# A change to a kernel

A Trainium2 kernel in raw Bass. Each change is traced through the code before it is run; then its result is given, and at the end why.

## The inputs

From the reference program:

~~~python
D_MODEL = 1024
BATCH = 1
SEQ = 1024
DEPTH = 1
DEC_BATCH = 1
DEC_SEQ = 32
PAST_LEN = 128
CHUNK = 64
D_POOL = 512
N_POOL_GROUPS = 4
POOL_GROUP = D_POOL // N_POOL_GROUPS
POOL_WINDOWS = (2, 4, 8, 16)
POOL_HIST = max(POOL_WINDOWS) - 1
D_CONV = 512
CONV_WIDTH = 31
CONV_HIST = CONV_WIDTH - 1
N_EXPERT_GROUPS = 4
EXPERTS_PER_GROUP = 8
TOP_K_INNER = 2
D_EXPERT = 256
IN_COLS = D_POOL + 2 * D_CONV + 2 * D_MODEL
RMS_EPS = 1e-6
LN_EPS = 1e-5
kernel_name = "gated_pool_conformer_hiermoe_stream"
_drawn_inputs = setup_inputs
def setup_inputs(seed: int = 0) -> dict:
    key = jax.random.key(seed)
    ks = jax.random.split(key, 24)
    n = lambda k, s, sc: jax.random.normal(k, s, jnp.float32) * sc
    G, E, F = N_EXPERT_GROUPS, EXPERTS_PER_GROUP, D_EXPERT
    return {
        'x_prompt': n(ks[0], (BATCH, SEQ, D_MODEL), 1.0),
        'x_sample': n(ks[1], (DEC_BATCH, DEC_SEQ, D_MODEL), 1.0),
        'state_pool': n(ks[2], (DEPTH, DEC_BATCH, POOL_HIST, D_POOL), 1.0),
        'state_conv': n(ks[3], (DEPTH, DEC_BATCH, CONV_HIST, D_CONV), 0.5),
        'g_mix': 1.0 + n(ks[4], (DEPTH, D_MODEL), 0.05),
        'w_in': n(ks[5], (DEPTH, D_MODEL, IN_COLS), D_MODEL ** -0.5),
        'w_pool_grp': n(ks[6], (DEPTH, N_POOL_GROUPS, POOL_GROUP, POOL_GROUP), POOL_GROUP ** -0.5),
        'pool_scale': 1.0 + n(ks[7], (DEPTH, D_POOL), 0.1),
        'w_pool_out': n(ks[8], (DEPTH, D_POOL, D_MODEL), D_POOL ** -0.5),
        'w_dw': n(ks[9], (DEPTH, CONV_WIDTH, D_CONV), CONV_WIDTH ** -0.5),
        'b_dw': n(ks[10], (DEPTH, D_CONV), 0.02),
        'ln_g': 1.0 + n(ks[11], (DEPTH, D_CONV), 0.05),
        'ln_b': n(ks[12], (DEPTH, D_CONV), 0.02),
        'w_conv_out': n(ks[13], (DEPTH, D_CONV, D_MODEL), D_CONV ** -0.5),
        'w_out': n(ks[14], (DEPTH, D_MODEL, D_MODEL), D_MODEL ** -0.5),
        'g_ffn': 1.0 + n(ks[15], (DEPTH, D_MODEL), 0.05),
        'w_rg': n(ks[16], (DEPTH, D_MODEL, G), D_MODEL ** -0.5),
        'b_rg': n(ks[17], (DEPTH, G), 0.01),
        'w_re': n(ks[18], (DEPTH, D_MODEL, G * E), D_MODEL ** -0.5),
        'b_re': n(ks[19], (DEPTH, G * E), 0.01),
        'w_gate': n(ks[20], (DEPTH, G, E, D_MODEL, F), D_MODEL ** -0.5),
        'w_up': n(ks[21], (DEPTH, G, E, D_MODEL, F), D_MODEL ** -0.5),
        'w_down': n(ks[22], (DEPTH, G, E, F, D_MODEL), F ** -0.5),
        'g_final': 1.0 + n(ks[23], (D_MODEL,), 0.05),
    }
def setup_inputs(seed=0):
    import zlib
    import numpy as np
    out = dict(_drawn_inputs(seed))
    spreads = {}
    factors = {'ln_b': 4.574, 'b_re': 3.455, 'b_rg': 5.94}
    for name, (base, spread) in spreads.items():
        noise = np.random.default_rng([zlib.crc32(name.encode()), seed]).standard_normal(out[name].shape)
        drawn = base * np.exp(spread * noise) if base else spread * noise
        out[name] = __import__('jax').numpy.asarray(drawn.astype(out[name].dtype))
    for name, factor in factors.items():
        out[name] = (out[name] * factor).astype(out[name].dtype)
    return out
~~~

## The kernel

This version passes the check below. Parts that the changes do not touch are left out, as marked.

~~~python
from contextlib import ExitStack
import concourse.bass as bass
from concourse import mybir
ACT = mybir.ActivationFunctionType
ALU = mybir.AluOpType
AX = mybir.AxisListType
F32 = mybir.dt.float32
F32R = mybir.dt.float32r
BF16 = mybir.dt.bfloat16
U32 = mybir.dt.uint32
I32 = mybir.dt.int32
P = 128
D = 1024
KD = D // P
SEQ = 1024
DEC = 32
LN_W = 272
T = SEQ + DEC
TILES = (T + P - 1) // P
LAST = T - (TILES - 1) * P
XS, XN = 4, 3
CH = T // 3
# ... lines 23 to 30 left out
VW = HIST + SEQ + HIST + DEC
CWID = SEQ + HIST + DEC
G = 4
E = 8
GE = G * E
F = 256
KF = F // P
# ... lines 38 to 44 stand in the diff
def build(nc, I, O):
    with ExitStack() as ctx:
        def sem(name):
            return ctx.enter_context(nc.semaphore(name))
        cursor = [16512]
        def region(nbytes):
            o = cursor[0]
# ... lines 52 to 54 left out
        def at(name, shape, dt, offset):
            return nc.alloc_sbuf_tensor_at(name, shape, dt, offset=offset)
# ... lines 57 to 61 left out
        HT = KD * T
        r_h = region((2 * HT + P - DEC) * 4)
        r_m = region(max(KD * T, TILES * D) * 4)
        r_uv = region(GR * (UW + VW) * 4)
        r_yp = region(2 * GR * T * 4)
        r_w = region(6 * KD * P * 4)
        r_s = region(2 * T * 4)
# ... lines 69 to 81 left out
        W_AT = [(r_w + s * 4096, r_w + 12288 + s * 4096) for s in range(3)] + [(r_x, r_s + 4096)]
# ... lines 83 to 92 left out
        diff = at("diff", [P, T], F32, r_win + 8704)
        assert 2 * UW * 4 <= 8704 and r_win + 8704 + T * 4 <= r_x
        d_hi = at("d_hi", [P, GR, T], F32R, r_yp)
        d_lo = at("d_lo", [P, GR, T], F32R, r_yp + GR * T * 4)
        y_hi = at("y_hi", [P, GR, T], F32R, r_yp)
        y_lo = at("y_lo", [P, GR, T], F32R, r_yp + GR * T * 4)
        a_hi = at("a_hi", [P, GR, T], F32R, r_uv + GR * UW * 4)
        a_lo = at("a_lo", [P, GR, CWID], F32R, r_uv)
        M = at("M", [P, KD, T], F32, r_m)
        x1 = at("x1", [P, TILES, D], F32, r_m)
        S = at("S", [P, 2, T], F32, r_s)
        r_v = r_uv + GR * UW * 4
        ln_sq = at("ln_sq", [P, GR, T], F32, r_v)[:, :, SEQ - LN_W:SEQ]
        ln_rstd = at("ln_rstd", [P, LN_W], F32, r_v + (GR * VW - LN_W) * 4)
        xr = at("xr", [P, 2, 512], F32, r_s)
        WO_AT = [[r_yp + q * 2 * T * 4 for q in range(4)], [r_uv + q * 8192 for q in range(4)]]
# ... lines 109 to 111 left out
        Gc = [at(f"Gc{j}", [P, T], F32, r_yp + (2 + j) * T * 4) for j in range(6)] + [S[:, 0, :], S[:, 1, :]]
        conv_out = at("conv_out", [32, 2, D_CONV], F32, r_s + T * 4)
# ... lines 114 to 119 left out
        eps_ln = small("eps_ln", [P, 1])
        sumsq = small("sumsq", [P, TILES])
        rstd = small("rstd", [P, TILES])
        eps_rms = small("eps_rms", [P, 1])
        h2 = at("h2", [P, 2, D], F32, r_w)
        h2T = at("h2T", [P, 2, KD, P], F32, r_w + 8192)
# ... lines 126 to 132 stand in the diff
            if start is not None:
                cur[0] = start
            n = 2 if dt is BF16 else 4
            for v in shape[1:]:
                n *= v
            o = cur[0]
            cur[0] += (n + 31) // 32 * 32
            return at(name, shape, dt, o)
        tri = const("tri", [P, P], start=r_wo)
        io_i = const("io_i", [P, GE], I32)
        io = const("io", [P, GE])
# ... lines 144 to 153 stand in the diff
        N9 = [P, TILES]
        gmax = const("gmax", N9, start=r_w + 8192)
        gmin = const("gmin", N9)
        zsum = const("zsum", N9)
        m1 = const("m1", N9)
# ... lines 159 to 179 stand in the diff
        wdn = [at(f"wdn{u}", [P, KF, D], F32, w_off[u] + 16384) for u in range(WB)]
        X = at("X", [P, 4, D], F32, r_h + 49152)
        Y = [at(f"Y{u}", [P, D], F32, o) for u, o in enumerate((r_uv + 24576, r_uv + 28672, r_s + 4352, r_wo))]
        XT = at("XT", [P, 2, KD, P], F32, r_yp + 24576)
        where = at("where", [P, 2, TILES, CAP], BF16, r_yp + 24576)
        sg = at("sg", [P, 2, KF, P], F32, r_w)
        AT_hi = at("AT_hi", [P, 2, KF, P], F32R, r_w + 2048)
        AT_lo = at("AT_lo", [P, 2, KF, P], F32R, r_w + 4096)
        AT = at("AT", [P, KF, P], F32, r_w + 6144)
        wdn_hi = [at("wdn_hi0", [P, D], F32R, r_w + 20480), at("wdn_hi1", [P, D], F32R, r_w + 12288)]
        wdn_lo = [at(f"wdn_lo{u}", [P, KF, D], F32R, w_off[u] + 16384) for u in range(WB)]
        yy = at("yy", [P, TILES, 2, D], F32, r_uv)
        assert r_uv + TILES * 2 * D * 4 <= r_w + 24576
        wts = const("wts", [P, TILES, 2], start=r_h + 65536)
        g_idx = const("g_idx", [P, GE])
        wrap = const("wrap", [P, GE])
        found = const("found", [P, GE])
        s_idx = const("s_idx", [P, GE])
        slot_f = const("slot_f", [P, CAP])
        g_now = const("g_now", [P, 4], U32)
        s_now = const("s_now", [P, WB], U32)
        np_i = const("np_i", [P, 1], I32)
        assert cur[0] <= r_m
        g_fin_b = at("g_fin_b", [P, D], F32, r_w + 16384)
        sq3 = at("sq3", [P, 2, D], F32, r_s)
        H2 = nc.dram_tensor("H2", (T, D), F32, kind="Internal").ap()
        YK = nc.dram_tensor("YK", (2 * T, D), F32, kind="Internal").ap()
        ps = ctx.enter_context(nc.psum_tensor("ps", [P, 8, 512], F32))
# ... lines 208 to 264 left out
        s_rc = sem("s_rc")
# ... lines 266 to 269 left out
        s_h2st = [sem("s_h2st0"), sem("s_h2st1")]
        s_h2T = sem("s_h2T")
        s_h2c = sem("s_h2c")
        s_lg = sem("s_lg")
        s_rt = sem("s_rt")
        s_ra = sem("s_ra")
# ... lines 276 to 281 stand in the diff
        s_prep = sem("s_prep")
        s_tx = sem("s_tx")
        s_xtA = sem("s_xtA")
        s_xtD = sem("s_xtD")
        s_gu = sem("s_gu")
        s_sg = sem("s_sg")
# ... lines 288 to 295 left out
        s_gc = sem("s_gc")
# ... lines 297 to 312 left out
        def x_rows(t):
            return (xp[t * P:(t + 1) * P, :], P) if t < TILES - 1 else (I["x_sample"][0], LAST)
        def wait(eng, s, v):
            if not isinstance(v, int) or v > 0:
# ... lines 317 to 326 left out
        def rounds(eng, one):
            one(0)
            eng.wait_ge(s_np, 1)
            n = eng.value_load(np_i[0:1, 0:1], min_val=1, max_val=PASSES)
# ... lines 331 to 398 left out
        BIAS, LN_G, LN_B, SCALE = 0, GR, 2 * GR, 3 * GR
        @block.sync
        def _(sp):
# ... lines 402 to 456 left out
            sp.dma_start(g_ffn_b[:], I["g_ffn"][0].partition_broadcast(P)).then_inc(s_rc, 16)
            sp.dma_start(w_r[:, :, 0:G], I["w_rg"][0].rearrange("(p c) g -> p c g", p=P)).then_inc(s_rc, 16)
            sp.dma_start(w_r[:, :, G:NR], I["w_re"][0].rearrange("(p c) g -> p c g", p=P)).then_inc(s_rc, 16)
            sp.dma_start(b_r[:, 0:G], I["b_rg"][0].partition_broadcast(P)).then_inc(s_rc, 16)
            sp.dma_start(b_r[:, G:NR], I["b_re"][0].partition_broadcast(P)).then_inc(s_rc, 16)
            def h2_store(t):
                n = P if t < TILES - 1 else LAST
                sp.wait_ge(s_h2, t + 1)
                sp.dma_start(H2[t * P:t * P + n, :], h2[0:n, t % 2, :]).then_inc(s_h2st[t % 2], 16)
            def store(i, t):
                n = P if t < TILES - 1 else LAST
# ... lines 468 to 473 left out
            def load(e, it, u, part=None):
                parts = ((gate_v, wgu[u][:, 0], s_gu), (up_v, wgu[u][:, 1], s_gu), (down_v, wdn[u][:], s_down))
                for src, dst, s_used in parts if part is None else parts[part:part + 1]:
                    if part is None:
                        wait(sp, s_used, it - WB + 1)
                    s1 = src[e] if isinstance(e, int) else src[bass.ds(e, 1)].rearrange("a p k f -> (a p) k f")
# ... lines 480 to 499 left out
            for part in (1, 2):
                load(WB - 1, 0, WB - 1, part)
# ... lines 502 to 505 left out
            sp.wait_ge(s_np, 1)
            n_pass = sp.value_load(np_i[0:1, 0:1], min_val=1, max_val=PASSES)
# ... lines 508 to 514 left out
            for t in TAIL:
                n = P if t < TILES - 1 else LAST
# ... lines 517 to 522 left out
        def _(pool):
            pool.memset(ident[:], 0.0).then_inc(s_zero, 1)
            pool.wait_ge(s_zero, 1)
            pool.affine_select(out=ident[:], in_=ident[:], compare_op=ALU.not_equal, fill=1.0,
                               base=0, pattern=[[-1, P]], channel_multiplier=1).then_inc(s_ident, 1)
# ... lines 528 to 534 left out
            done = [0]
            def link(op):
                done[0] += 1
                op.then_inc(s_tr, 1)
                pool.wait_ge(s_tr, done[0])
            pool.wait_ge(s_ylo, len(GRP))
            link(pool.memset(tri[:], 1.0))
# ... lines 542 to 557 stand in the diff
            pool.memset(X[:], 0.0).then_inc(s_ct, 1)
            pool.wait_ge(s_h2st[0], 16 * ((TILES + 1) // 2))
            pool.wait_ge(s_h2st[1], 16 * (TILES // 2))
            pool.wait_ge(s_ct, 1)
            g_bound = pool.alloc_register("g_bound")
            s_bound = pool.alloc_register("s_bound")
            def gather(p, i, u):
                pool.wait_ge(s_gc, p * GE + i * WB + u + 1)
                pool.reg_add(g_bound, pool.zero_reg, T - 1)
                pool.indirect_dma_start(out=X[0:CAP, u, :], out_offset=None, in_=H2,
                                        in_offset=bass.IndirectOffsetOnAxis(ap=g_now[0:CAP, u:u + 1], axis=0),
                                        bounds_check=g_bound, oob_is_err=False).then_inc(s_xg[u], 16)
            def scatter(p, i, u):
# ... lines 571 to 573 left out
                pool.reg_add(s_bound, pool.zero_reg, 2 * T - 1)
                pool.indirect_dma_start(out=YK, out_offset=bass.IndirectOffsetOnAxis(ap=s_now[0:CAP, u:u + 1], axis=0),
                                        in_=Y[u][0:CAP, :], in_offset=None,
# ... lines 577 to 592 left out
        def _(act):
            def h_hi_copy(t):
                n = P if t < TILES - 1 else LAST
                act.wait_ge(s_xT, t + 1)
                for q in range(2):
                    a = act.activation(h_hi[:, 4 * q:4 * q + 4, t * P:t * P + n], turned(t, q, n), ACT.Copy)
                a.then_inc(s_hhi, 1)
            def split_hi(m):
                s, K = slot_of(m), depth(m)
                act.wait_ge(s_w[s], 16 * load_count(m))
                act.activation(w_hi[s][:, 0:K], w_raw[s][:, 0:K], ACT.Copy).then_inc(s_whi, 1)
# ... lines 604 to 610 left out
            for t in range(TILES):
                n = P if t < TILES - 1 else LAST
# ... lines 613 to 618 left out
                act.activation(rstd[0:n, t:t + 1], sumsq[0:n, t:t + 1], ACT.Sqrt, scale=1.0 / D, bias=eps_rms[0:n, :]).then_inc(s_std, 1)
                if t == 6:
                    act.wait_ge(s_ident, 2)
                    grow(V, 0, 0, 0, HIST, ACT.Copy)
                if t == 8:
                    grow(U, GR - 1, 2, 0, PH, ACT.Copy)
                    grow(V, 0, 0, 1, HIST, ACT.Copy)
# ... lines 626 to 634 left out
            act.activation(grp_hi[:], grp_raw[:], ACT.Copy).then_inc(s_grphi, 1)
            grow(U, GR - 1, 2, 1, PH, ACT.Copy)
            grow(V, 0, 0, 2, HIST, ACT.Sigmoid)
            grow(U, GR - 1, 2, 2, PH, ACT.Copy)
            def diff_hi(n):
                g = GR - 1 - n
                act.wait_ge(s_diff, n + 1)
                act.activation(d_hi[:, g, :], diff[:], ACT.Copy).then_inc(s_dhi, 1)
            def group_hi(i):
                g, c = GRP[i]
                act.wait_ge(s_grp, i + 1)
                act.activation(y_hi[:, g, c * CH:(c + 1) * CH], ps[:, 6 + i % 2, 0:CH], ACT.Copy,
                               scale=vecs[:, SCALE + g:SCALE + g + 1]).then_inc(s_yhi, 1)
# ... lines 648 to 650 left out
            def evict(m, c):
# ... lines 652 to 654 left out
                elif kind == "u":
                    grow(U, j, m, c, PH, ACT.Copy)
# ... lines 657 to 676 left out
            def swish(p):
# ... lines 678 to 680 left out
                for g in range(GR):
                    for (x, y, n) in pieces:
                        op = act.activation(C[:, g, y:y + n], C[:, g, x:x + n], ACT.Silu,
                                            scale=vecs[:, LN_G + g:LN_G + g + 1], bias=vecs[:, LN_B + g:LN_B + g + 1])
                op.then_inc(s_silu, 1)
            def m_hi(j):
                act.wait_ge(s_madd, 3 * (j + 1))
                act.activation(h_hi[:, j, :], M[:, j, :], ACT.Copy).then_inc(s_mhi, 1)
            def wo_split_hi(h, q):
                act.wait_ge(s_wo[h][q], 16)
                act.activation(wo_hi[h][q][:], wo_raw[h][q][:], ACT.Copy).then_inc(s_wohi, 1)
# ... lines 692 to 737 left out
            for c in range(CHUNKS):
                act.wait_ge(s_madd, 3 * (KD - 1) + c + 1)
                act.activation(h_hi[:, KD - 1, c * CH:(c + 1) * CH], M[:, KD - 1, c * CH:(c + 1) * CH], ACT.Copy).then_inc(s_mhi, 1)
# ... lines 741 to 744 left out
            def h2_turned(t):
                n = P if t < TILES - 1 else LAST
                act.wait_ge(s_h2T, t + 1)
                wait(act, s_lg, t - 1)
                for q in range(2):
                    src = ps[:, 4 + q, :].rearrange("p (k t) -> p k t", k=4)[:, :, 0:n]
                    a = act.activation(h2T[:, t % 2, 4 * q:4 * q + 4, 0:n], src, ACT.Copy)
                a.then_inc(s_h2c, 1)
            for t in range(TILES):
                n = P if t < TILES - 1 else LAST
                act.wait_ge(s_res, TILES + t + 1)
                wait(act, s_sq2, t)
                act.activation(squares2[0:n, :], x1[0:n, t, :], ACT.Square, accum_out=sumsq[0:n, t:t + 1]).then_inc(s_sq2, 1)
                act.wait_ge(s_sq2, t + 1)
                act.activation(rstd[0:n, t:t + 1], sumsq[0:n, t:t + 1], ACT.Sqrt, scale=1.0 / D,
                               bias=eps_rms[0:n, :]).then_inc(s_std2, 1)
# ... lines 761 to 766 stand in the diff
            act.activation(ex[:], ex[:], ACT.Exp).then_inc(s_re, 1)
            def x_turned(it, b):
                act.wait_ge(s_tx, it + 1)
                wait(act, s_gu, it - 1)
                act.activation(XT[:, b, 0:4, 0:CAP], ps[:, 0, :].rearrange("p (c t) -> p c t", c=4)[:, :, 0:CAP], ACT.Copy).then_inc(s_xtA, 1)
            def y_out(it, u, uses):
                act.wait_ge(s_down, it + 1)
                wait(act, s_ys[u], 16 * uses)
                act.activation(Y[u][0:CAP, 0:512], ps[0:CAP, 4 + 2 * (u % 2), :], ACT.Copy).then_inc(s_yA, 1)
            def step(p, i, u):
# ... lines 777 to 780 left out
                act.activation(sg[:, b, :, 0:CAP], ps[:, 2 + b, 0:KF * CAP].rearrange("p (c t) -> p c t", c=KF), ACT.Silu).then_inc(s_sg, 1)
                if not (isinstance(i, int) and i == GE // WB - 1 and u == WB - 1):
                    x_turned(it + 1, 1 - b)
                if not (isinstance(i, int) and i == 0 and u == 0):
# ... lines 785 to 787 left out
                for c in range(KF):
                    op = act.activation(wdn_hi[c][:], wdn[u][:, c, :], ACT.Copy)
# ... lines 790 to 795 left out
            act.activation(den[:, 0:1], eps_rms[:], ACT.Sqrt)
            for i, t in enumerate(TAIL):
                n = P if t < TILES - 1 else LAST
# ... lines 799 to 802 left out
                act.activation(rstd[0:n, t:t + 1], sumsq[0:n, t:t + 1], ACT.Sqrt, scale=1.0 / D,
                               bias=eps_rms[0:n, :]).then_inc(s_fs, 1)
        @block.vector
        def _(dve):
            def h_lo_split(t):
                n = P if t < TILES - 1 else LAST
                dve.wait_ge(s_hhi, t + 1)
                for q in range(2):
                    d = dve.tensor_tensor(h_lo[:, 4 * q:4 * q + 4, t * P:t * P + n], turned(t, q, n),
                                          h_hi[:, 4 * q:4 * q + 4, t * P:t * P + n].bitcast(F32), ALU.subtract)
                d.then_inc(s_hlo, 1)
            def split_lo(m):
                s, K = slot_of(m), depth(m)
                dve.wait_ge(s_whi, m + 1)
                dve.tensor_tensor(w_lo[s][:, 0:K], w_raw[s][:, 0:K], w_hi[s][:, 0:K].bitcast(F32),
                                  ALU.subtract).then_inc(s_wlo, 1)
            dve.wait_ge(s_const, 16)
            for t in range(TILES):
                n = P if t < TILES - 1 else LAST
                dve.wait_ge(s_std, t + 1)
                dve.reciprocal(rstd[0:n, t:t + 1], rstd[0:n, t:t + 1]).then_inc(s_rstd, 1)
# ... lines 824 to 826 left out
                dve.scalar_tensor_tensor(out=xn[0:n, t % XN, :], in0=xs[0:n, t % XS, :], scalar=rstd[0:n, t:t + 1],
                                         in1=g_mix_b[0:n, :], op0=ALU.mult, op1=ALU.mult).then_inc(s_xn, 1)
# ... lines 829 to 836 left out
            dve.tensor_tensor(grp_lo[:], grp_raw[:], grp_hi[:].bitcast(F32), ALU.subtract).then_inc(s_grplo, 1)
            def glu(m, c):
# ... lines 839 to 844 left out
                for (a, pos, w) in runs(c, HIST):
                    op = dve.tensor_tensor(V[:, j, pos:pos + w], V[:, j, pos:pos + w], ps[:, bank_of(m, c), a:a + w], ALU.mult)
# ... lines 847 to 863 left out
            def taps(count):
                for _ in range(count):
# ... lines 866 to 869 left out
                    if k == 0:
                        dve.wait_ge(s_evD, EV_D[(AT_PANEL[("ga", g)], 2)])
                        op = dve.tensor_scalar(C[:, g, :], V[:, g, 0:CWID], w_dw[:, g, 0:1], vecs[:, BIAS + g:BIAS + g + 1],
                                               ALU.mult, ALU.add)
                    else:
                        dve.wait_ge(s_conv, last_tap[g])
                        op = dve.scalar_tensor_tensor(out=C[:, g, :], in0=V[:, g, k:k + CWID], scalar=w_dw[:, g, k:k + 1],
                                                      in1=C[:, g, :], op0=ALU.mult, op1=ALU.add)
# ... lines 878 to 882 left out
            def link(op):
                pooled[0] += 1
                op.then_inc(s_pool, 1)
                dve.wait_ge(s_pool, pooled[0])
            def pool_group(m):
# ... lines 888 to 891 left out
                for k in range(g + 1):
                    lag, lo = 1 << k, (2 << k) - 1
                    link(dve.tensor_tensor(win[:, k % 2, lo:UW], src[:, lo:UW], src[:, lo - lag:UW - lag], ALU.add))
                    src = win[:, k % 2, :]
                dve.tensor_tensor(diff[:, 0:w - 1], src[:, PH:PH + w - 1], inv_cnt[:, 0:w - 1], ALU.mult).then_inc(s_pool, 1)
                pooled[0] += 1
                dve.scalar_tensor_tensor(out=diff[:, w - 1:SEQ], in0=src[:, PH + w - 1:PH + SEQ], scalar=1.0 / w,
                                         in1=U[:, g, PH + w - 1:PH + SEQ], op0=ALU.mult, op1=ALU.subtract)
                dve.wait_ge(s_pool, pooled[0])
                dve.tensor_tensor(diff[:, 0:w - 1], diff[:, 0:w - 1], U[:, g, PH:PH + w - 1], ALU.subtract)
                dve.scalar_tensor_tensor(out=diff[:, SEQ:T], in0=src[:, UW - DEC:UW], scalar=1.0 / w,
                                         in1=U[:, g, UW - DEC:UW], op0=ALU.mult, op1=ALU.subtract).then_inc(s_diff, 1)
            def diff_lo(n):
# ... lines 905 to 907 left out
                dve.tensor_tensor(d_lo[:, g, :], diff[:], d_hi[:, g, :].bitcast(F32), ALU.subtract).then_inc(s_dlo, 1)
            def group_lo(i):
                g, c = GRP[i]
                dve.wait_ge(s_yhi, i + 1)
                dve.scalar_tensor_tensor(out=y_lo[:, g, c * CH:(c + 1) * CH], in0=ps[:, 6 + i % 2, 0:CH],
                                         scalar=vecs[:, SCALE + g:SCALE + g + 1],
                                         in1=y_hi[:, g, c * CH:(c + 1) * CH].bitcast(F32),
                                         op0=ALU.mult, op1=ALU.subtract).then_inc(s_ylo, 1)
            def gated(m):
# ... lines 917 to 921 left out
                for c in range(CHUNKS):
                    dve.wait_ge(s_evA, EV_A[(AT_PANEL[("gp", j)], c)])
                    dve.wait_ge(s_mm, mm_count(m, c))
                    dve.tensor_tensor(M[:, j, c * CH:(c + 1) * CH], S[:, j % 2, c * CH:(c + 1) * CH],
                                      ps[:, bank_of(m, c), 0:CH], ALU.mult).then_inc(s_evD, 1)
            def merged(m):
                j = PANELS[m][1]
                for c in range(CHUNKS):
# ... lines 930 to 932 left out
                    dve.tensor_tensor(gc, gc, ps[:, bank_of(m, c), 0:CH], ALU.mult).then_inc(s_evD, 1)
                for c in range(CHUNKS):
                    mc = M[:, j, c * CH:(c + 1) * CH]
                    dve.wait_ge(s_evD, EV_D[(m, c)])
                    dve.tensor_tensor(mc, mc, Gc[j][:, c * CH:(c + 1) * CH], ALU.add).then_inc(s_madd, 1)
            def m_lo(j):
                dve.wait_ge(s_mhi, j + 1)
                dve.tensor_tensor(h_lo[:, j, :], M[:, j, :], h_hi[:, j, :].bitcast(F32), ALU.subtract).then_inc(s_mlo, 1)
            def wo_split_lo(h, q):
                dve.wait_ge(s_wohi, 4 * h + q + 1)
                dve.tensor_tensor(wo_lo[h][q][:], wo_raw[h][q][:], wo_hi[h][q][:].bitcast(F32), ALU.subtract).then_inc(s_wolo, 1)
            def wide(ap, w):
                return ap.unsqueeze(1).to_broadcast((P, GR, w))
            def ln_centre(p):
                a, w = LN_PIECES[p]
                dve.wait_ge(s_mean, p + 1)
                dve.tensor_tensor(C[:, :, a:a + w], C[:, :, a:a + w], wide(ps[:, 6, 0:w], w), ALU.subtract).then_inc(s_cen, 1)
            def ln_scale(p):
                a, w = LN_PIECES[p]
                dve.wait_ge(s_lstd, p + 1)
                dve.reciprocal(ln_rstd[:, 0:w], ln_rstd[:, 0:w]).then_inc(s_lrec, 1)
                dve.wait_ge(s_lrec, p + 1)
                dve.tensor_tensor(C[:, :, a:a + w], C[:, :, a:a + w], wide(ln_rstd[:, 0:w], w), ALU.mult).then_inc(s_norm, 1)
            def swish_split(p):
                a, w = LN_PIECES[p]
                e = min(a + w, T)
# ... lines 959 to 961 left out
                dve.tensor_tensor(a_lo[:, :, a:e], C[:, :, a:e], a_hi[:, :, a:e].bitcast(F32), ALU.subtract).then_inc(s_alo, 1)
# ... lines 963 to 1041 left out
            for c in range(CHUNKS):
                dve.wait_ge(s_mhi, KD + c)
                dve.tensor_tensor(h_lo[:, KD - 1, c * CH:(c + 1) * CH], M[:, KD - 1, c * CH:(c + 1) * CH],
                                  h_hi[:, KD - 1, c * CH:(c + 1) * CH].bitcast(F32), ALU.subtract).then_inc(s_mlo, 1)
            def h2_tile(t):
                n = P if t < TILES - 1 else LAST
                dve.wait_ge(s_std2, t + 1)
                dve.reciprocal(rstd[0:n, t:t + 1], rstd[0:n, t:t + 1]).then_inc(s_rs2, 1)
                dve.wait_ge(s_rs2, t + 1)
                if t == 0:
                    dve.wait_ge(s_rc, 16 * 5)
                wait(dve, s_h2T, t - 1)
                wait(dve, s_h2st[t % 2], 16 * (t // 2))
                dve.scalar_tensor_tensor(out=h2[0:n, t % 2, :].rearrange("r (c p) -> r p c", c=KD),
                                         in0=x1[0:n, t, :].rearrange("r (p c) -> r p c", c=KD), scalar=rstd[0:n, t:t + 1],
                                         in1=g_ffn_b[0:n, :].rearrange("r (p c) -> r p c", c=KD),
                                         op0=ALU.mult, op1=ALU.mult).then_inc(s_h2, 1)
            for n in range(2 * TILES):
                h, t = divmod(n, TILES)
                rows = P if t < TILES - 1 else LAST
                dve.wait_ge(s_o, n + 1)
                dve.wait_ge(s_xr[n % 2], 16 * (n // 2 + 1))
                dve.tensor_tensor(x1[0:rows, t, h * 512:(h + 1) * 512], xr[0:rows, n % 2, :], ps[0:rows, n % 4, :],
                                  ALU.add).then_inc(s_res, 1)
# ... lines 1066 to 1069 left out
            done = [0]
            def chain(op):
                done[0] += 1
                op.then_inc(s_rt, 1)
                dve.wait_ge(s_rt, done[0])
            def b3(ap, n):
# ... lines 1076 to 1090 stand in the diff
                chain(dve.scalar_tensor_tensor(out=eq[:], in0=eq[:], scalar=-2.0 * n, in1=row(io, n),
# ... lines 1092 to 1140 stand in the diff
                dve.tensor_copy(XT[:, b, 4:8, 0:CAP], ps[:, 1, :].rearrange("p (c t) -> p c t", c=4)[:, :, 0:CAP]).then_inc(s_xtD, 1)
            def column(ap, e):
                return ap[0:CAP, e:e + 1] if isinstance(e, int) else ap[0:CAP, bass.ds(e, 1)]
            def g_column(e, u):
                dve.tensor_copy(g_now[0:CAP, u:u + 1], column(g_idx, e)).then_inc(s_gc, 1)
            def y_out(it, u, uses, e):
                dve.wait_ge(s_down, it + 1)
                wait(dve, s_ys[u], 16 * uses)
                dve.tensor_copy(s_now[0:CAP, u:u + 1], column(s_idx, e))
                dve.tensor_copy(Y[u][0:CAP, 512:1024], ps[0:CAP, 5 + 2 * (u % 2), :]).then_inc(s_yD, 1)
            def step(p, i, u):
                it = p * GE + i * WB + u
                b = u % 2
                if not (isinstance(i, int) and i == GE // WB - 1):
                    g_column(i * WB + u + WB, u)
# ... lines 1156 to 1158 left out
                dve.tensor_tensor(AT[:, :, 0:CAP], sg[:, b, :, 0:CAP],
                                  ps[:, 2 + b, KF * CAP:2 * KF * CAP].rearrange("p (c t) -> p c t", c=KF),
                                  ALU.mult).then_inc(s_prod, 1)
                dve.wait_ge(s_prod, it + 1)
                dve.tensor_copy(AT_hi[:, b, :, 0:CAP], AT[:, :, 0:CAP]).then_inc(s_athi, 1)
                dve.wait_ge(s_athi, it + 1)
                dve.tensor_tensor(AT_lo[:, b, :, 0:CAP], AT[:, :, 0:CAP], AT_hi[:, b, :, 0:CAP].bitcast(F32),
                                  ALU.subtract).then_inc(s_act, 1)
                if not (isinstance(i, int) and i == GE // WB - 1 and u == WB - 1):
                    x_turned(it + 1, 1 - b)
                if not (isinstance(i, int) and i == 0 and u == 0):
                    y_out(it - 1, (u - 1) % WB, p * (GE // WB) + i + (u - 1) // WB, i * WB + u - 1)
                dve.wait_ge(s_dnhi, it + 1)
# ... lines 1172 to 1178 stand in the diff
                    step_no[0] += 1
                    op.then_inc(s_prep, 1)
                    dve.wait_ge(s_prep, p * PREP + step_no[0])
                if not isinstance(p, int):
# ... lines 1183 to 1197 stand in the diff
            rounds(dve, one)
            def rows_of(i):
                return P if TAIL[i] < TILES - 1 else LAST
            def add_expert(i, k, s_done):
                t, n = TAIL[i], rows_of(i)
                dve.scalar_tensor_tensor(out=x1[0:n, t, :], in0=yy[0:n, t, k, :], scalar=wts[0:n, t, k:k + 1],
                                         in1=x1[0:n, t, :], op0=ALU.mult, op1=ALU.add).then_inc(s_done, 1)
            def root(i):
                t, n = TAIL[i], rows_of(i)
                dve.wait_ge(s_fs, i + 1)
                dve.reciprocal(rstd[0:n, t:t + 1], rstd[0:n, t:t + 1]).then_inc(s_fr, 1)
            def finished(i):
                t, n = TAIL[i], rows_of(i)
                dve.wait_ge(s_fr, i + 1)
                dve.scalar_tensor_tensor(out=x1[0:n, t, :], in0=x1[0:n, t, :], scalar=rstd[0:n, t:t + 1],
                                         in1=g_fin_b[0:n, :], op0=ALU.mult, op1=ALU.mult).then_inc(s_fo, 1)
# ... lines 1214 to 1227 left out
        def _(pe):
# ... lines 1229 to 1235 left out
            def turn(t):
                n = P if t < TILES - 1 else LAST
# ... lines 1238 to 1340 left out
            def h2_turn(t):
                n = P if t < TILES - 1 else LAST
                pe.wait_ge(s_h2, t + 1)
                wait(pe, s_h2c, t)
                for c in range(KD):
                    m = pe.transpose(ps[:, 4 + c // 4, (c % 4) * P:(c % 4) * P + n], h2[0:n, t % 2, c * P:(c + 1) * P],
                                     ident[0:n, 0:n])
                m.then_inc(s_h2T, 1)
# ... lines 1349 to 1357 stand in the diff
                for k in ks:
                    if n < 2:
                        pe.wait_ge(s_mlo, k + 1 if k < KD - 1 else KD - 1 + min(CHUNKS, ((t + 1) * P + CH - 1) // CH))
                    if n == 2 and k == KD - 1:
                        pe.wait_ge(s_mlo, KD - 1 + CHUNKS)
                    if t == 0:
                        pe.wait_ge(s_wolo, 4 * h + k // 2 + 1)
                    o = k * T + t * P
# ... lines 1366 to 1389 left out
                    logits(t - 2)
            logits(TILES - 2)
            h2_turn(TILES - 1)
            logits(TILES - 1)
            pe.wait_ge(s_cum, 1)
            aflat = A[:].rearrange("p t e -> p (t e)")
# ... lines 1396 to 1406 stand in the diff
                wait(pe, s_xtD, it)
                for c in range(KD):
                    r = P if c == 0 else CAP
                    m = pe.transpose(ps[:, c // 4, (c % 4) * P:(c % 4) * P + r], X[0:r, u, c * P:(c + 1) * P], ident[0:r, 0:r])
                m.then_inc(s_tx, 1)
            def down(it, u):
# ... lines 1413 to 1417 left out
                for h in range(2):
                    cols = slice(h * 512, (h + 1) * 512)
                    for c in range(KF):
                        for q, (a, w) in enumerate(((AT_hi, wdn_hi[c][:, cols]), (AT_lo, wdn_hi[c][:, cols]),
                                                    (AT_hi, wdn_lo[u][:, c, cols]))):
# ... lines 1423 to 1425 left out
            def step(p, i, u):
# ... lines 1427 to 1432 left out
                for h in range(2):
                    for f in range(KF):
                        o = (h * KF + f) * CAP
                        for c in range(KD):
                            m = pe.matmul(ps[:, 2 + b, o:o + CAP], wgu[u][:, h, c, f * P:(f + 1) * P], XT[:, b, c, 0:CAP],
                                          start=(c == 0), stop=(c == KD - 1))
                m.then_inc(s_gu, 1)
                if not (isinstance(i, int) and i == GE // WB - 1 and u == WB - 1):
                    x_turn(it + 1, (u + 1) % WB, p * (GE // WB) + i + (u + 1) // WB)
                if not (isinstance(i, int) and i == 0 and u == 0):
                    down(it - 1, (u - 1) % WB)
            def one(p):
# ... lines 1445 to 1453 stand in the diff
                down(p * GE + GE - 1, WB - 1)
            rounds(pe, one)
_INS = ['x_prompt', 'x_sample', 'state_pool', 'state_conv', 'g_mix', 'w_in', 'w_pool_grp', 'pool_scale',
        'w_pool_out', 'w_dw', 'b_dw', 'ln_g', 'ln_b', 'w_conv_out', 'w_out', 'g_ffn', 'w_rg', 'b_rg', 'w_re',
        'b_re', 'w_gate', 'w_up', 'w_down', 'g_final']
_OUTS = [('y_prompt', (1, SEQ, D)), ('y_sample', (1, DEC, D)), ('new_pool_prompt', (1, 1, PH, D_POOL)),
# ... lines 1460 to 1476 left out
~~~

## The check

Each version is built for the chip and then run in the instruction-level simulator with its race detector on. The run must end, and the outputs must be finite and agree with the reference within bounds. A version can fail by a data race, a semaphore race, a deadlock, NaN or inf, wrong values, a read of memory that it has not written, or a refusal by the build. The simulator fills memory that was never written with NaN and refuses most reads of bytes that still belong to an earlier tile.

## Change 1, to the kernel above

~~~diff
--- before.py
+++ after.py
@@ -38,7 +38,7 @@
 NR = G + GE
 CAP = 104
 PASSES = (T + CAP - 1) // CAP
-NOWHERE = 1.0e6
+TOP = 2048.0
 WB = 4
 RMS_EPS = 1e-6
 LN_EPS = 1e-5
@@ -126,7 +126,6 @@
         g_ffn_b = at("g_ffn_b", [P, D], F32, r_w + 16384)
         w_r = at("w_r", [P, KD, NR], F32, r_w + 20480)
         b_r = at("b_r", [P, NR], F32, r_w + 21632)
-        L = at("L", [P, TILES, NR], F32, r_w + 21792)
         squares2 = at("squares2", [P, D], F32, r_s + 4096)
         cur = [r_wo]
         def const(name, shape, dt=F32, start=None):
@@ -144,10 +143,11 @@
         thr = const("thr", [P, PASSES - 1])
         tri_b = const("tri_b", [P, P], BF16)
         one_b = const("one_b", [P, P], BF16)
-        row_i = const("row_i", [P, TILES, 2], I32)
-        row_f = const("row_f", [P, TILES, 2])
-        row_hi = const("row_hi", [P, TILES, 2], BF16)
-        row_lo = const("row_lo", [P, TILES, 2])
+        row_i = const("row_i", [P, TILES], I32)
+        part_i = const("part_i", [P, 1], I32)
+        row_hi = const("row_hi", [P, TILES])
+        row_lo = const("row_lo", [P, 1])
+        one_f = const("one_f", [P, P])
         slot_i = const("slot_i", [P, CAP], I32)
         valid = const("valid", [P, 1])
         assert cur[0] <= r_wo + 4096
@@ -159,21 +159,22 @@
         m2 = const("m2", N9)
         ex = const("ex", N9)
         den = const("den", N9)
-        rank = const("rank", [P, TILES, 2])
+        rank = const("rank", [P, 2, TILES])
         tg = const("tg", [P, TILES, G])
         og = const("og", [P, TILES, G])
         dg = const("dg", [P, TILES, G])
         les = const("les", [P, TILES, E])
         te = const("te", [P, TILES, E])
         oe = [const("oe0", [P, TILES, E]), const("oe1", [P, TILES, E])]
+        oes = const("oes", [P, TILES, E])
         ge8 = const("ge8", [P, PASSES - 1])
         nmax = const("nmax", [P, 1])
         np_f = const("np_f", [P, 1])
         assert cur[0] <= r_w + 12288
         slot_rows = const("slot_rows", [P, 2, TILES, 2, GE], BF16, start=r_s)
-        Ek = [const("Ek0", [P, TILES, G, E]), const("Ek1", [P, TILES, G, E])]
+        Ek = const("Ek", [P, 2, TILES, GE])
         A = const("A", [P, TILES, GE], BF16)
-        tmp32 = const("tmp32", [P, TILES, G, E])
+        tmp = const("tmp", [P, 2, TILES, GE])
         assert cur[0] <= r_s + 8448
         w_off = [r_yp, r_h, r_h + 24576, r_uv]
         wgu = [at(f"wgu{u}", [P, 2, KD, F], F32, w_off[u]) for u in range(WB)]
@@ -276,6 +277,10 @@
         s_re = sem("s_re")
         s_cum = sem("s_cum")
         s_rk = sem("s_rk")
+        s_cnt = sem("s_cnt")
+        s_one = sem("s_one")
+        s_ek = sem("s_ek")
+        s_lo = sem("s_lo")
         s_np = sem("s_np")
         s_where = sem("s_where")
         s_rows = sem("s_rows")
@@ -542,16 +547,18 @@
             pool.affine_select(out=tri[:], in_=tri[:], compare_op=ALU.is_gt, fill=0.0, base=0,
                                pattern=[[1, P]], channel_multiplier=-1)
             pool.iota(io_i[:], pattern=[[1, GE]], base=0, channel_multiplier=0)
-            pool.iota(row_i[:], pattern=[[P, TILES], [T, 2]], base=1, channel_multiplier=1)
-            link(pool.iota(slot_i[:], pattern=[[1, CAP]], base=0, channel_multiplier=0))
+            pool.memset(one_f[:], 1.0).then_inc(s_one, 1)
+            pool.iota(row_i[:], pattern=[[-P, TILES]], base=int(TOP), channel_multiplier=0)
+            pool.iota(part_i[:], pattern=[[0, 1]], base=0, channel_multiplier=-1)
+            link(pool.iota(slot_i[:].rearrange("p (a b) -> p a b", b=8), pattern=[[1, CAP // 8], [CAP // 8, 8]],
+                           base=0, channel_multiplier=0))
             pool.tensor_copy(io[:], io_i[:])
             pool.tensor_copy(tri_b[:], tri[:])
             pool.memset(one_b[:], 1.0)
-            link(pool.tensor_copy(row_f[:], row_i[:]))
+            pool.tensor_copy(row_hi[:], row_i[:])
+            link(pool.tensor_copy(row_lo[:], part_i[:]))
             pool.tensor_scalar(thr[:], io[:, 0:PASSES - 1], float(CAP), float(CAP), ALU.mult, ALU.add)
-            link(pool.tensor_copy(row_hi[:], row_f[:]))
-            link(pool.tensor_tensor(row_lo[:], row_f[:], row_hi[:], ALU.subtract))
-            link(pool.tensor_scalar(valid[:], row_f[:, TILES - 1, 0:1], float(T + 1), None, ALU.is_lt))
+            link(pool.tensor_scalar(valid[:], row_lo[:], -float(LAST), None, ALU.is_gt))
             pool.wait_ge(s_o, 2 * TILES)
             link(pool.tensor_copy(slot_f[:], slot_i[:]))
             pool.sem_inc(s_tri, 1)
@@ -761,6 +768,9 @@
                 if t >= 1:
                     h2_turned(t - 1)
             h2_turned(TILES - 1)
+            for k in range(2):
+                act.wait_ge(s_ek, k + 1)
+                act.activation(slot_rows[:, k, :, 1], Ek[:, k], ACT.Copy, scale=row_lo[:]).then_inc(s_lo, 1)
             act.wait_ge(s_ra, 1)
             act.activation(dg[:], dg[:], ACT.Exp).then_inc(s_re, 1)
             act.wait_ge(s_ra, 2)
@@ -1076,15 +1086,11 @@
                 return ap.unsqueeze(2).to_broadcast((P, TILES, n))
             def row(ap, n):
                 return ap[:, 0:n].unsqueeze(1).to_broadcast((P, TILES, n))
-            chain(dve.memset(L[:], 0.0))
             dve.wait_ge(s_lg, TILES)
             dve.wait_ge(s_tri, 1)
             lview = ps[:, 6, 0:TILES * NR].rearrange("p (t r) -> p t r", r=NR)
-            dve.tensor_tensor(L[:, 0:TILES - 1, :], lview[:, 0:TILES - 1, :],
-                              b_r[:].unsqueeze(1).to_broadcast((P, TILES - 1, NR)), ALU.add)
-            chain(dve.tensor_tensor(L[0:LAST, TILES - 1, :], lview[0:LAST, TILES - 1, :], b_r[0:LAST, :], ALU.add))
-            lg = L[:, :, 0:G]
-            le = L[:, :, G:NR].rearrange("p t (g e) -> p t g e", g=G)
+            lg = lview[:, :, 0:G]
+            le = lview[:, :, G:NR].rearrange("p t (g e) -> p t g e", g=G)
             def first_max(vals, best, eq, pick, n):
                 chain(dve.tensor_reduce(best[:], vals, AX.X, ALU.max))
                 chain(dve.tensor_tensor(eq[:], vals, b3(best[:], n), ALU.is_equal))
@@ -1092,49 +1098,52 @@
                                               op0=ALU.mult, op1=ALU.add))
                 chain(dve.tensor_reduce(gmin[:], eq[:], AX.X, ALU.min))
                 chain(dve.tensor_tensor(pick[:], eq[:], b3(gmin[:], n), ALU.is_equal))
+            def in_group(part, out):
+                return dve.tensor_tensor(out.rearrange("p t (g e) -> p t g e", g=G),
+                                         og[:].unsqueeze(3).to_broadcast((P, TILES, G, E)),
+                                         part[:].unsqueeze(2).to_broadcast((P, TILES, G, E)), ALU.mult)
             first_max(lg, gmax, tg, og, G)
-            dve.tensor_tensor(dg[:], lg, b3(gmax[:], G), ALU.subtract).then_inc(s_ra, 1)
-            chain(dve.tensor_tensor(tmp32[:], le, og[:].unsqueeze(3).to_broadcast((P, TILES, G, E)), ALU.mult))
-            chain(dve.tensor_reduce(les[:], tmp32[:].rearrange("p t g e -> p t e g"), AX.X, ALU.add))
+            chain(dve.tensor_scalar(og[:, TILES - 1, :], og[:, TILES - 1, :], valid[:], None, ALU.mult))
+            picked = tmp[:, 0].rearrange("p t (g e) -> p t g e", g=G)
+            chain(dve.tensor_tensor(picked, le, og[:].unsqueeze(3).to_broadcast((P, TILES, G, E)), ALU.mult))
+            chain(dve.tensor_reduce(les[:], picked.rearrange("p t g e -> p t e g"), AX.X, ALU.add))
             first_max(les[:], m1, te, oe[0], E)
             chain(dve.scalar_tensor_tensor(out=les[:], in0=oe[0][:], scalar=-1.0e30, in1=les[:], op0=ALU.mult, op1=ALU.add))
             first_max(les[:], m2, te, oe[1], E)
-            dve.tensor_tensor(ex[:], m2[:], m1[:], ALU.subtract).then_inc(s_ra, 1)
+            chain(dve.tensor_tensor(oes[:], oe[0][:], oe[1][:], ALU.add))
+            in_group(oes, A[:]).then_inc(s_cum, 1)
             for k in range(2):
-                chain(dve.tensor_tensor(Ek[k][:], og[:].unsqueeze(3).to_broadcast((P, TILES, G, E)),
-                                       oe[k][:].unsqueeze(2).to_broadcast((P, TILES, G, E)), ALU.mult))
-            flat = [e[:].rearrange("p t g e -> p t (g e)") for e in Ek]
-            chain(dve.tensor_tensor(A[:], flat[0], flat[1], ALU.add))
-            dve.tensor_scalar(A[:, TILES - 1, :], A[:, TILES - 1, :], valid[:], None, ALU.mult).then_inc(s_cum, 1)
+                in_group(oe[k], Ek[:, k]).then_inc(s_ek, 1)
             for k in range(2):
-                chain(dve.tensor_scalar(flat[k][:, TILES - 1, :], flat[k][:, TILES - 1, :], valid[:], None, ALU.mult))
-            dve.wait_ge(s_re, 2)
-            chain(dve.tensor_reduce(zsum[:], dg[:], AX.X, ALU.add))
-            chain(dve.tensor_scalar(den[:], ex[:], 1.0, None, ALU.add))
-            chain(dve.tensor_tensor(den[:], den[:], zsum[:], ALU.mult))
-            chain(dve.reciprocal(wts[:, :, 0], den[:]))
-            chain(dve.tensor_tensor(wts[:, :, 1], wts[:, :, 0], ex[:], ALU.mult))
-            for k in range(2):
-                dve.tensor_tensor(slot_rows[:, k, :, 0], flat[k], b3(row_hi[:, :, k], GE), ALU.mult)
-                chain(dve.tensor_tensor(slot_rows[:, k, :, 1], flat[k], b3(row_lo[:, :, k], GE), ALU.mult))
+                dve.wait_ge(s_ek, k + 1)
+                chain(dve.tensor_tensor(slot_rows[:, k, :, 0], Ek[:, k], b3(row_hi[:], GE), ALU.mult))
             dve.wait_ge(s_rk, 1)
             ranks = ps[:, 7, 0:TILES * GE].rearrange("p (t e) -> p t e", e=GE)
-            tmpf = tmp32[:].rearrange("p t g e -> p t (g e)")
             def placed(k):
                 return dve.tensor_tensor(where[:, k], slot_f[:].unsqueeze(1).to_broadcast((P, TILES, CAP)),
-                                         b3(rank[:, :, k], CAP), ALU.is_equal)
+                                         b3(rank[:, k, :], CAP), ALU.is_equal)
+            chain(dve.tensor_tensor(tmp[:], Ek[:], ranks.unsqueeze(1).to_broadcast((P, 2, TILES, GE)), ALU.mult))
+            chain(dve.tensor_reduce(rank[:], tmp[:], AX.X, ALU.add))
             for k in range(2):
-                chain(dve.tensor_tensor(tmpf, flat[k], ranks, ALU.mult))
-                chain(dve.tensor_reduce(rank[:, :, k], tmpf, AX.X, ALU.add))
                 placed(k).then_inc(s_where, 1)
-            dve.wait_ge(s_h2st[0], 16 * ((TILES + 1) // 2))
-            dve.wait_ge(s_h2st[1], 16 * (TILES // 2))
-            for half in (AT_hi, AT_lo):
-                chain(dve.memset(half[:, :, :, CAP:P].bitcast(F32), 0.0))
-            chain(dve.tensor_reduce(nmax[:], ps[:, 5, 0:GE], AX.X, ALU.max))
-            chain(dve.tensor_tensor(ge8[:], nmax[:].to_broadcast((P, PASSES - 1)), thr[:], ALU.is_gt))
-            chain(dve.tensor_reduce(np_f[:], ge8[:], AX.X, ALU.add))
-            dve.tensor_scalar(np_i[:], np_f[:], 1.0, None, ALU.add).then_inc(s_np, 1)
+            def passes_and_weights():
+                dve.tensor_tensor(dg[:], lg, b3(gmax[:], G), ALU.subtract).then_inc(s_ra, 1)
+                dve.tensor_tensor(ex[:], m2[:], m1[:], ALU.subtract).then_inc(s_ra, 1)
+                dve.wait_ge(s_cnt, 1)
+                chain(dve.tensor_reduce(nmax[:], ps[:, 5, 0:GE], AX.X, ALU.max))
+                chain(dve.tensor_tensor(ge8[:], nmax[:].to_broadcast((P, PASSES - 1)), thr[:], ALU.is_gt))
+                chain(dve.tensor_reduce(np_f[:], ge8[:], AX.X, ALU.add))
+                dve.tensor_scalar(np_i[:], np_f[:], 1.0, None, ALU.add).then_inc(s_np, 1)
+                dve.wait_ge(s_h2st[0], 16 * ((TILES + 1) // 2))
+                dve.wait_ge(s_h2st[1], 16 * (TILES // 2))
+                for half in (AT_hi, AT_lo):
+                    chain(dve.memset(half[:, :, :, CAP:P].bitcast(F32), 0.0))
+                dve.wait_ge(s_re, 2)
+                chain(dve.tensor_reduce(zsum[:], dg[:], AX.X, ALU.add))
+                chain(dve.tensor_scalar(den[:], ex[:], 1.0, None, ALU.add))
+                chain(dve.tensor_tensor(den[:], den[:], zsum[:], ALU.mult))
+                chain(dve.reciprocal(wts[:, :, 0], den[:]))
+                chain(dve.tensor_tensor(wts[:, :, 1], wts[:, :, 0], ex[:], ALU.mult))
             def x_turned(it, b):
                 dve.wait_ge(s_tx, it + 1)
                 wait(dve, s_gu, it - 1)
@@ -1172,7 +1181,7 @@
                 for c in range(KF):
                     op = dve.tensor_tensor(wdn_lo[u][:, c, :], wdn[u][:, c, :], wdn_hi[c][:].bitcast(F32), ALU.subtract)
                 op.then_inc(s_dnlo, 1)
-            PREP = 7
+            PREP = 6
             def one(p):
                 step_no = [0]
                 def prep(op):
@@ -1183,15 +1192,17 @@
                     for k in range(2):
                         placed(k).then_inc(s_where, 1)
                 dve.wait_ge(s_rows, p + 1)
-                prep(dve.tensor_reduce(found[0:CAP], ps[0:CAP, 6, 0:2 * GE].rearrange("p (h e) -> p e h", h=2), AX.X, ALU.add))
-                prep(dve.tensor_scalar(wrap[0:CAP], found[0:CAP], 0.0, NOWHERE, ALU.is_equal, ALU.mult))
-                prep(dve.scalar_tensor_tensor(out=s_idx[0:CAP], in0=found[0:CAP], scalar=-1.0, in1=wrap[0:CAP], op0=ALU.add, op1=ALU.add))
-                prep(dve.tensor_scalar(wrap[0:CAP], s_idx[0:CAP], float(T), 1.0, ALU.is_ge, ALU.mult))
-                prep(dve.scalar_tensor_tensor(out=g_idx[0:CAP], in0=wrap[0:CAP], scalar=-float(T), in1=s_idx[0:CAP], op0=ALU.mult, op1=ALU.add))
+                slots = ps[0:CAP, 4, 0:4 * GE]
+                prep(dve.tensor_reduce(found[0:CAP], slots.rearrange("p (h e) -> p e h", h=4), AX.X, ALU.add))
+                dve.tensor_scalar(g_now[0:CAP, 0:WB], found[0:CAP, 0:WB], -1.0, TOP, ALU.mult, ALU.add).then_inc(s_gc, WB)
+                prep(dve.tensor_scalar(g_idx[0:CAP], found[0:CAP], -1.0, TOP, ALU.mult, ALU.add))
+                prep(dve.tensor_scalar(s_idx[0:CAP], found[0:CAP], -2.0, 2.0 * TOP, ALU.mult, ALU.add))
+                prep(dve.tensor_reduce(wrap[0:CAP], slots[:, 2 * GE:4 * GE].rearrange("p (h e) -> p e h", h=2), AX.X, ALU.add))
+                prep(dve.scalar_tensor_tensor(out=s_idx[0:CAP], in0=wrap[0:CAP], scalar=0.0, in1=s_idx[0:CAP],
+                                              op0=ALU.is_gt, op1=ALU.add))
                 prep(dve.tensor_scalar(rank[:], rank[:], -float(CAP), None, ALU.add))
-                for u in range(WB):
-                    g_column(u, u)
-                prep(dve.scalar_tensor_tensor(out=s_idx[0:CAP], in0=g_idx[0:CAP], scalar=2.0, in1=wrap[0:CAP], op0=ALU.mult, op1=ALU.add))
+                if isinstance(p, int):
+                    passes_and_weights()
                 x_turned(p * GE, 0)
                 groups(dve, step, p)
                 y_out(p * GE + GE - 1, WB - 1, (p + 1) * (GE // WB) - 1, GE - 1)
@@ -1349,9 +1360,13 @@
             def logits(t):
                 n = P if t < TILES - 1 else LAST
                 pe.wait_ge(s_h2c, t + 1)
+                if t == 0:
+                    pe.wait_ge(s_one, 1)
+                    pe.wait_ge(s_rc, 16 * 5)
+                pe.matmul(ps[:, 6, t * NR:(t + 1) * NR], one_f[0:1, :], b_r[0:1, :], start=True, stop=False)
                 for c in range(KD):
-                    m = pe.matmul(ps[0:n, 6, t * NR:(t + 1) * NR], h2T[:, t % 2, c, 0:n], w_r[:, c, :],
-                                  start=(c == 0), stop=(c == KD - 1))
+                    m = pe.matmul(ps[:, 6, t * NR:(t + 1) * NR], h2T[:, t % 2, c, :], w_r[:, c, :],
+                                  start=False, stop=(c == KD - 1))
                 m.then_inc(s_lg, 1)
             def out_part(n, ks):
                 h, t = divmod(n, TILES)
@@ -1396,11 +1411,12 @@
             pe.matmul(ps[:, 7, 0:TILES * GE], tri_b[:], aflat, start=True, stop=False)
             for t in range(TILES - 1):
                 rest = TILES - 1 - t
-                pe.matmul(ps[:, 7, (t + 1) * GE:TILES * GE].rearrange("p (t e) -> p t e", e=GE), one_b[:],
-                          A[:, t:t + 1, :].to_broadcast((P, rest, GE)), start=False, stop=(rest == 1))
+                m = pe.matmul(ps[:, 7, (t + 1) * GE:TILES * GE].rearrange("p (t e) -> p t e", e=GE), one_b[:],
+                              A[:, t:t + 1, :].to_broadcast((P, rest, GE)), start=False, stop=(rest == 1))
+            m.then_inc(s_rk, 1)
             for t in range(TILES):
                 m = pe.matmul(ps[:, 5, 0:GE], one_b[:], A[:, t, :], start=(t == 0), stop=(t == TILES - 1))
-            m.then_inc(s_rk, 1)
+            m.then_inc(s_cnt, 1)
             def x_turn(it, u, quarter):
                 pe.wait_ge(s_xg[u], 16 * (quarter + 1))
                 wait(pe, s_xtA, it)
@@ -1445,9 +1461,12 @@
                 wait(pe, s_yA, p * GE)
                 for k in range(2):
                     pe.wait_ge(s_where, 2 * p + k + 1)
+                    if isinstance(p, int):
+                        pe.wait_ge(s_lo, k + 1)
                     for t in range(TILES):
-                        m = pe.matmul(ps[0:CAP, 6, 0:2 * GE], where[:, k, t, :], slot_rows[:, k, t].rearrange("p h e -> p (h e)"),
-                                      start=(t + k == 0), stop=(t == TILES - 1 and k == 1))
+                        m = pe.matmul(ps[0:CAP, 4, 2 * k * GE:2 * (k + 1) * GE], where[:, k, t, :],
+                                      slot_rows[:, k, t].rearrange("p h e -> p (h e)"),
+                                      start=(t == 0), stop=(t == TILES - 1))
                 m.then_inc(s_rows, 1)
                 x_turn(p * GE, 0, p * (GE // WB))
                 groups(pe, step, p)
~~~

### Trace

1. Hunks in order.
 - `NOWHERE` becomes `TOP = 2048.0`.
 - `L` goes away.
 - Constants at `r_wo`: `row_i` [P,9], `part_i`, `row_hi` f32, `row_lo` [P,1], `one_f` [P,P].
 - Constants at `r_w+8192`: `rank` becomes [P,2,9], `oes` is new. At `r_s`: `Ek` is one tensor, `tmp` doubles.
 - Semaphores `s_cnt`, `s_one`, `s_ek`, `s_lo`.
 - Pool: new iotas, `slot_i` permuted, `valid` from `row_lo`.
 - ACT writes `slot_rows[:, k, :, 1]`.
 - DVE: logits read directly in bank 6; masking on `og`; the softmax and pass count move into `passes_and_weights`; index arithmetic changes; `PREP` 7 to 6.
 - PE: bias by matmul, full 128 rows for the last tile; `s_rk` moved earlier, `s_cnt` added; row lookup moves from bank 6 to bank 4, 128 columns.

2. Space. TILES = 9, LAST = 32, PASSES = 11.
 - At `r_wo`, using the visible constants: 512+128+128+64+256+256+64+32+64+32+512+416+32 = 2496, limit 4096.
 - At `r_w+8192`: seven 64s (448), rank 96, three 160s (480), five 288s (1440), 64, 32, 32: 2592, limit 4096.
 - At `r_s`: 2304 + 2304 + 576 + 2304 = 7488, limit 8448.
 All fit.

3. Overlays. `tmp` spans r_s+5184 to r_s+7488 and `squares2` spans r_s+4096 to r_s+8192. ACT's last `squares2` write precedes `s_std2`, `h2`, the transpose and `s_lg` = 9, which DVE awaits before writing `tmp`. `Y[2]` at r_s+4352 overlaps `Ek`, `A` and `tmp`; it is first written for it=2, after the DVE work of pass 0's setup, which itself waited on `s_cnt` (last PE read of `A`) and `s_rows` (after ACT's `s_lo`). `Y[3]` over `thr` and `row_lo` comes later still. The small constants overlay `h2T` slot 0, but their first DVE write follows `s_lg` = 9.

4. Bias matmul. `one_f[0:1, :]` against `b_r[0:1, :]`, contraction 1, output 128 x 36, start=True; then eight matmuls with start=False add to it. The Trainium skill's PSUM page says `first_mm` clears bits of the whole bank but not data. At t=1 the clear touches tile 0's columns, whose group is finished; its data stays. Total 9*36 = 324 columns, within one bank. Writers: `one_f` by the Pool memset with `s_one`, awaited at t=0; `b_r` by DMA, awaited at `s_rc` 80. Pool's memset sits after `s_ylo`, well upstream, so it cannot depend on the logits.

5. Does the last tile read unwritten `h2T`? For t=8 slot 0, ACT writes columns 0:32 only; columns 32:128 hold tile 6, written in full and finite. ACT's overwrite waits for `s_lg` 7, tile 6's logits. Rows 32:127 of tile 8 thus hold finite duplicates, which `valid` must remove.

6. Masking. `part_i` = -p, so `row_lo` = -p, and `valid` is -p > -32, true for p = 0..31. `og[:, 8, :]` is multiplied by it before `picked`, `A` and `Ek`. For invalid rows `les` is 0, m1 and m2 stay finite, `A` and `Ek` are 0. `oes` has exactly two ones per row since the first pick is pushed to -1e30, so `A` is 0/1, exact in bf16.

7. Row codes. `row_i` = 2048 - 128t: 2048 down to 1024, all multiples of 128 and exact in bf16; -p down to -127 is exact too. `found` = 2048 - row. Row 0: 2048, g = 0. Row 600 (t=4, p=88): 1536-88 = 1448, g = 600. Row 1055: 1024-31 = 993, g = 1055. Empty: found 0, g = 2048 > 1055, and s = 4096 > 2111, both out of bounds and skipped. s = 2g, plus one if the k=1 columns 64:128 sum above 0; the smallest real code is 993, so the test is sound.

8. `slot_i`: column 8a+b holds a+13b, a in 0..12, b in 0..7, covering 0..103 once each. `placed` compares ranks to those values, so slots are merely permuted; gather, transpose and scatter all use the same partition. Nothing visible assumes filled slots come first.

9. `slot_rows`: DVE writes half 0, ACT half 1, disjoint 64-byte runs. ACT waits `s_ek` k+1; `row_lo` reaches it through DVE's `s_tri` wait. PE waits `s_where` (after DVE's chained writes) and `s_lo` k+1. Rows remain fixed in later rounds, so the `isinstance(p, int)` guard loses nothing. A per-partition scale with Copy is already a form used by `group_hi`.

10. Bank 4. For k=1, start=True clears bits only; k=0's 64 columns keep their sums. Before pass 0, ACT's `h2_turned(8)` read bank 4 before `s_h2c` 9, awaited by `logits(8)`. For p ≥ 1, bank 4 is read by ACT's `y_out` for even u, and `wait(pe, s_yA, p * GE)` covers it; DVE's half uses banks 5 and 7. After the lookup, does `down(0)` overwrite bank 4 before DVE reads `slots`? Its `AT_hi`/`AT_lo` operands come from DVE's step, later in DVE order; the exact waits in `down` are left out but unaltered.

11. Late reads of banks 5 and 6. `dg` reads `lg` in bank 6 after `s_rows`; PE then goes to `x_turn`, banks 0 and 1. `down(1)` is the next writer of 6 and `down(0)` of 5, both behind DVE products issued after `passes_and_weights`. Each DVE instruction has at most one PSUM tensor. PE counting into bank 5 while DVE reads bank 7 is two banks, no collision.

12. `s_rk` sits on the matmul of t=7. The TensorE page states MATMULs complete in program order, so all rank sums are in. `tmp` [P,2,9,32] takes `Ek` times broadcast ranks and reduces to [P,2,9], matching `b3(rank[:, k, :], CAP)`.

13. `s_gc`: one instruction adds WB = 4, then 28 `g_column` calls add 1 each: 32 per pass, matching `p * GE + ...`. The Trainium skill's main page says compute semaphores increment by 1; is 4 refused? It stands as a rule of thumb there, and `then_inc` takes a value; no printed line of the builder settles it, so it remains a residual risk. `g_now` reuse in pass 1 follows all pass 0 gathers via `s_xg`, PE, `s_rows`.

14. `PREP`: found, g_idx, s_idx, wrap, s_idx, rank = 6. The `g_now` write sits between two readers of `found`, after its wait. The in-place `s_idx` update waits for both inputs.

15. Deadlock? DVE gives `s_ek` before waiting `s_rk`; ACT needs `s_ek` before `s_ra`; PE needs `s_lo` and `s_where` for `s_rows`; DVE then gives `s_ra`, waits `s_cnt` (already issued by PE) and `s_re`. ACT exponentials need only `s_ra`. `s_np` comes before `s_re`. No cycle. The `s_h2st` waits still precede the `AT_hi` memset; ACT's `sg` over `h2` is behind the gather, which Pool gates on the same stores.

16. Weighing. No certain fault was found. The riskiest new access is the late read of bank 6 for `dg`, closed by DVE order: the products that `down(1)` needs follow `passes_and_weights`. The increment by 4 is the remaining doubt, as a build refusal. The forecast is a pass.

Verdict before the run: it passes the check (chance of passing: 80 in 100).

### Result

The version passed the check. It also gave the right result on a Trainium2 chip.

## Why change 1 passed

A near version produced NaN or inf:

~~~text
NonfiniteError: dt.float32@dg_159_set:[[36, 128], [1, 36]]_acted has 261 nonfinite elements, 5.6640625%
~~~

From that version to this one:

~~~diff
--- before.py
+++ after.py
@@ -1193,5 +1193,5 @@
                         placed(k).then_inc(s_where, 1)
                 dve.wait_ge(s_rows, p + 1)
-                slots = ps[0:CAP, 6, 0:4 * GE]
+                slots = ps[0:CAP, 4, 0:4 * GE]
                 prep(dve.tensor_reduce(found[0:CAP], slots.rearrange("p (h e) -> p e h", h=4), AX.X, ALU.add))
                 dve.tensor_scalar(g_now[0:CAP, 0:WB], found[0:CAP, 0:WB], -1.0, TOP, ALU.mult, ALU.add).then_inc(s_gc, WB)
@@ -1465,5 +1465,5 @@
                         pe.wait_ge(s_lo, k + 1)
                     for t in range(TILES):
-                        m = pe.matmul(ps[0:CAP, 6, 2 * k * GE:2 * (k + 1) * GE], where[:, k, t, :],
+                        m = pe.matmul(ps[0:CAP, 4, 2 * k * GE:2 * (k + 1) * GE], where[:, k, t, :],
                                       slot_rows[:, k, t].rearrange("p h e -> p (h e)"),
                                       start=(t == 0), stop=(t == TILES - 1))
~~~

The easiest break is the raw logits' longer life. The old kernel copied them into `L` at once. Now `lg = lview[:, :, 0:G]` stays in bank 6, and `dg[:], lg, b3(gmax[:], G), ALU.subtract` runs inside `passes_and_weights`, after the wait on `s_rows`. What keeps it right is the lookup's new home, `ps[0:CAP, 4, 2 * k * GE:2 * (k + 1) * GE]`.

The near version left the lookup in bank 6, columns 0:128, partitions 0:104. Logits take 36 columns per tile, so the group logits of tiles 0 to 3 (columns 0:4, 36:40, 72:76, 108:112) were overwritten. Columns 0:4 and 72:76 then held `row_hi` codes of 1024 to 2048 for filled slots. Subtracting the old `gmax` and applying `ACT.Exp` overflows fp32. The other two ranges held `-p` sums, which stay finite. The message names `dg` after ACT, 36 columns on 128 partitions, with 261 of 4608 nonfinite. At most 8 × 104 = 832 entries can hold such codes, but each range holds codes only for the slots of one choice `k`. Each choice places 1056 rows over 32 experts, 33 per expert on average, or about 264 in eight columns, so 261 fits (the exact fill is not shown).

The rule comes from the code: no other write to the bytes of a value read in place may come before its last read. The wait on `s_rows` orders the `dg` read after the lookup's write, so the two do not race, and the message reports values only.

The trace in hindsight. The forecast was right. Step 11 decided it: it saw `dg` read bank 6 after `s_rows` and listed the later writers. Steps 1 and 10 placed the lookup in bank 4, but step 16 credits only DVE order and does not say that a lookup in bank 6 would have destroyed `lg`.

One detail of step 14 is false: the `g_now` write does not sit between two readers of `found`. It is the first reader, directly after the chained reduce that writes `found`; its claim that the wait covers it holds, and the verdict is unaffected. Recounted: 2496, 2592 and 7488 bytes; codes 2048, 1448 and 993; 4 + 28 = 32 for `s_gc`; six `prep` calls.

Steps 10 and 11 rest partly on the left-out waits in `down`. The result settles step 13's doubt: `then_inc(s_gc, WB)` builds and runs, on the chip as well.

To carry over. When a change drops an SBUF copy and reads a PSUM result in place, list every write to those bank columns up to the new last read, including lookups that reused the bank because the copy had freed it.
